# Transformer block with causal attention, gated convolution branch and gated feed-forward

A Trainium2 kernel in Tile, and a series of changes to it. Each change is traced through the code, then its result is given.

The kernel normalises the input, forms query, key and value projections, and runs a depthwise convolution branch beside causal attention before gates merge the two and a gated feed-forward network closes the block. Matrix operands are split into a rounded `hi` by ScalarE and a remainder `lo` by VectorE, and TensorE accumulates the cross products in PSUM. Most weights and some re-read activations pass through four rotating `raw` slots, the weights on into four `whi` and four `wlo` slots, while larger intermediates are spilled to DRAM tiles and fetched back. Inside `manual_schedule` blocks the listed engines keep the order of the code. Everywhere else the tracked reads, writes and slot releases, with the `issue_after` edges, order the work.

## The inputs

The reference program's inputs, by name, type and shape:

~~~text
x: float32 [1, 1024, 1024]
norm1_g: float32 [1, 1024]
w_in: float32 [1, 1024, 7168]
gate_b: float32 [1, 2048]
conv_w: float32 [1, 31, 1024]
conv_b: float32 [1, 1024]
conv_norm_g: float32 [1, 1024]
w_conv_out: float32 [1, 1024, 1024]
q_norm_g: float32 [1, 64]
k_norm_g: float32 [1, 64]
w_attn_out: float32 [1, 1024, 1024]
w_out: float32 [1, 1024, 1024]
norm2_g: float32 [1, 1024]
w_up: float32 [1, 1024, 5632]
ffn_conv_w: float32 [1, 3, 5632]
ffn_conv_b: float32 [1, 5632]
w_down: float32 [1, 2816, 1024]
~~~

## The kernel

This version passes the check below. Parts that the changes do not touch are left out, as marked.

~~~python
from collections import deque
from contextlib import ExitStack
import numpy as np
import concourse.bass as bass
import concourse.bacc as bacc
import concourse.tile as tile
from concourse import mybir
from concourse.bass_utils import run_bass_kernel_spmd
from concourse.masks import make_identity
from concourse._compat import with_exitstack
F32 = mybir.dt.float32
F32R = mybir.dt.float32r
AF = mybir.ActivationFunctionType
ALU = mybir.AluOpType
AX = mybir.AxisListType
PSUM = bass.MemoryType.PSUM
DRAM = bass.MemoryType.DRAM
P = 128
D = 1024
T = 1024
KT = D // P
H = 16
DH = 64
DFF = 2816
FT = DFF // P
CW = 31
FW = 3
EPS = 1e-6
LAG = 2
WARM = 7
FRONT = (1, 1, 0, 0, 0, 1, 0, 1)
BEHIND = (1, 1, 1, 1, 0, 1, 1, 0)
BACK = 5
PLAIN = (10, 11)
LATE = (12, 13, 14, 15)
PAIRS = ((0, 1), (2, 3), (4, 5), (6, 7), (8, 9))
COVER = 15
C_CW = 0
C_CB = C_CW + KT * CW
C_CG = C_CB + KT
C_GB = C_CG + KT
C_FW = C_GB + 2 * KT
C_FB = C_FW + 2 * FT * FW
C_QG = C_FB + 2 * FT
C_KG = C_QG + 1
C_N = C_KG + 1
@with_exitstack
def block_kernel(ctx: ExitStack, tc: tile.TileContext, x, xT, x0, g2, pack, mask,
# ... lines 49 to 51 left out
    cst = ctx.enter_context(tc.tile_pool(name="cst", bufs=1))
    wp = ctx.enter_context(tc.tile_pool(name="wp", bufs=1))
    psA = ctx.enter_context(tc.tile_pool(name="psA", bufs=2, space=PSUM))
    psB = ctx.enter_context(tc.tile_pool(name="psB", bufs=4, space=PSUM))
    dr = ctx.enter_context(tc.tile_pool(name="dr", bufs=1, space=DRAM))
    def big_ps(name):
        return psA.tile([P, T], F32, tag="A", name=name)
    def bank_ps(name):
        return psB.tile([P, 512], F32, tag="B", name=name)
    pk = cst.tile([P, C_N], F32, name="pk")
    ident = cst.tile([P, P], F32, name="ident")
    ones = cst.tile([P, P], F32, name="ones")
    mhalf = cst.tile([P, 8], F32, name="mhalf")
    qkg = cst.tile([P, 1], F32, name="qkg")
    def split(hi, lo, src):
        act.activation(hi, src, AF.Copy)
        dve.tensor_tensor(out=lo, in0=src, in1=hi.bitcast(F32), op=ALU.subtract)
    def stage(src, name):
        raw = wp.tile([P, 1024], F32, tag="raw", bufs=4, name=f"raw_{name}")
        sp.dma_start(raw.rearrange("p (a b) -> p a b", a=src.shape[1]) if len(src.shape) == 3 else raw, src)
        return raw
    def wsplit(src, name):
        hi = wp.tile([P, 1024], F32R, tag="whi", bufs=4, name=f"hi_{name}")[:, : src.shape[1]]
        lo = wp.tile([P, 1024], F32R, tag="wlo", bufs=4, name=f"lo_{name}")[:, : src.shape[1]]
        split(hi, lo, src)
        return hi, lo
    def wpiece(src, name, raw=None):
        raw = stage(src, name) if raw is None else raw
        hi, lo = wsplit(raw, name)
        if len(src.shape) == 3:
            hi = hi.rearrange("p (a b) -> p a b", a=src.shape[1])
            lo = lo.rearrange("p (a b) -> p a b", a=src.shape[1])
        return hi, lo
    def rstd_of(dst, ssq, n, tmp):
        dve.tensor_scalar(tmp, ssq, 1.0 / n, EPS, op0=ALU.mult, op1=ALU.add)
        pool.tensor_tensor(out=dst, in0=tmp, in1=mhalf[:, : tmp.shape[1]], op=ALU.pow)
# ... lines 88 to 95 left out
    def gemm_ch(ps, w, actT):
        for half in range(2):
            for _ in gemm_half(ps[:, half * 512 : half * 512 + 512], w, actT, half):
                pass
# ... lines 100 to 108 left out
    def product(o, wh, wl, bh, bl, start):
        for k in range(4):
            pe.matmul(o, wh[:, k, :], bh[:, k, :], start=(start and k == 0), stop=False, skip_group_check=not start)
            pe.matmul(o, wh[:, k, :], bl[:, k, :], start=False, stop=False, skip_group_check=not start)
            end = pe.matmul(o, wl[:, k, :], bh[:, k, :], start=False, stop=(k == 3), skip_group_check=not start)
        return end
    four = lambda t: t.rearrange("p (a b) -> p a b", b=P)
    def spill(dst, src):
        sp.dma_start(dst.bitcast(F32), src.bitcast(F32))
    def fetch(dst, src):
        sp.dma_start(dst.bitcast(F32), src.bitcast(F32))
    dq = [[dr.tile([P, 4, T], F32R, name=f"dq{i}_{a}") for a in range(2)] for i in range(2)]
    dk = [[dr.tile([P, 4, T], F32R, name=f"dk{i}_{a}") for a in range(2)] for i in range(2)]
    dv = [dr.tile([P, 8, 8, P], F32R, name=f"dv{i}") for i in range(2)]
    dh = dr.tile([P, KT, T], F32, name="dh")
    db12 = [dr.tile([P, 4, 512], F32R, name=f"db12_{i}") for i in range(2)]
    dgate = [dr.tile([P, T], F32, name=f"dgate{i}") for i in range(16)]
    da = dr.tile([P, KT, T], F32, name="da")
    dya = [dr.tile([P, T], F32, name=f"dya{i}") for i in range(8)]
    do_ = [dr.tile([P, KT, T], F32, name=f"do{i}") for i in range(2)]
    dff = [dr.tile([P, T], F32, name=f"dff{i}") for i in range(FT)]
    dx2 = [dr.tile([P, D], F32, name=f"dx2_{i}") for i in range(8)]
    dform = [[dr.tile([P, 1024], F32R, name=f"dform{f}_{i}") for i in range(7)] for f in range(3)]
    HALVES = (slice(0, 512), slice(512, 1024))
# ... lines 133 to 135 left out
    def ask_piece(hi, lo, src):
        pieces.append((hi, lo, src, count[2]))
        count[0] += 1
    half_done, highs = [], []
    def piece_low():
        while half_done:
            hi, lo, src = half_done.pop(0)
            dve.tensor_tensor(out=lo, in0=src, in1=hi.bitcast(F32), op=ALU.subtract)
            count[1] += 1
    def piece_high(age=0):
        if pieces and count[2] - pieces[0][3] >= age:
            hi, lo, src, _ = pieces.popleft()
            highs.append(act.activation(hi, src, AF.Copy))
            half_done.append((hi, lo, src))
    def one_piece():
        piece_low()
        piece_high()
        piece_low()
    def side_steps(hT, da, firsts, seconds):
        aT = []
        uses = []
        def ask_weights(src, name):
            raw = stage(src, name)
            hi = wp.tile([P, 1024], F32R, tag="whi", bufs=4, name=f"hi_{name}")
            lo = wp.tile([P, 1024], F32R, tag="wlo", bufs=4, name=f"lo_{name}")
# ... lines 161 to 168 left out
        def gate(c, half):
            def go(w):
# ... lines 171 to 181 left out
                sg = cst.tile([P, 512], F32, tag="f2", bufs=2, name=f"gs_{c}_{half}")
# ... lines 183 to 186 left out
        def conv_out(c, half):
            def go(w):
# ... lines 189 to 195 left out
                ya = cst.tile([P, 512], F32, tag="f2", bufs=2, name=f"ya_{c}_{half}")
# ... lines 197 to 215 left out
        for i, (_, n, go) in enumerate(uses):
# ... lines 217 to 227 left out
            yield from go(w)
    def load_split(dst, src, half, name, ks=range(0, KT, 2)):
        for k in ks:
            raw = stage(src[:, k : k + 2, half * 512 : half * 512 + 512], f"{name}{half}{k}")
            split(dst[0][half][:, k : k + 2, :], dst[1][half][:, k : k + 2, :],
                  raw.rearrange("p (a b) -> p a b", a=2))
    edge = ctx.enter_context(tc.tile_pool(name="edge", bufs=1, side="right"))
    edge.tile([P, 248], F32, name="edge")
    hb1_cm = tc.tile_pool(name="hb1", bufs=1, side="right", reuse_waits="tile")
    hb1 = hb1_cm.__enter__()
    def hb_tiles(pl, name):
        t = [[pl.tile([P, KT, 512], F32R, tag=f"hb{a}{h}", name=f"{name}{a}{h}") for a in range(2)]
             for h in range(2)]
        return [[t[h][a] for h in range(2)] for a in range(2)]
    p1a_cm = tc.tile_pool(name="ph1a", bufs=1, side="right")
    p1a = p1a_cm.__enter__()
    p1_cm = tc.tile_pool(name="ph1", bufs=1)
    p1 = p1_cm.__enter__()
    if True:
        t4 = lambda name, dt=F32: p1a.tile([P, 1024], dt, tag="t4", bufs=4, name=name)
        g1c = p1.tile([P, KT], F32, name="g1c")
        bias2 = p1.tile([P, KT], F32, name="bias2")
        xt_ = [[p1.tile([P, CW - 1 + T], F32, tag="apad", bufs=10, name=f"xT{half}_{i}") for i in range(4)]
# ... lines 251 to 256 left out
        raw0 = [wp.tile([P, 1024], F32, tag="raw", bufs=4, name=f"raw_gv{n}") for n in range(4)]
        def first_weights(k):
            for i, c in enumerate(sides(k)):
                sp.dma_start(of_piece(raw0, k)[:, c],
                             w_first[k].rearrange("p c -> (p c)").rearrange("(i p c) -> i p c", i=len(sides(k)), p=P)[i])
# ... lines 262 to 268 left out
        def natural(tt):
            xn[tt] = t4(f"xn_{tt}") if tt > 1 else p1.tile([P, CW - 1 + T], F32, tag="apad", bufs=10, name=f"xn_{tt}")[:, 0:T]
            return sp.dma_start(xn[tt], x[tt * P : (tt + 1) * P, :])
# ... lines 272 to 282 left out
        st1 = p1.tile([P, 2, 8], F32, name="st1")
        fr = p1.tile([P, 8], F32R, name="fr")
        ones_r = p1.tile([P, P], F32R, name="ones_r")
        def squares(tt):
            act.activation(xn[tt], xn[tt], AF.Square, accum_out=st1[:, 0, tt : tt + 1])
        def factors(half):
            c = slice(half * 4, half * 4 + 4)
            rstd_of(st1[:, 1, c], st1[:, 0, c], D, st1[:, 0, c])
# ... lines 291 to 296 left out
        def diagonals(half):
            c = slice(4 * half, 4 * half + 4)
            dgs[half] = [p1.tile([P, 527], F32R, tag="csum", bufs=1, name=f"dg_{half}")[:, 0:512],
                         p1.tile([P, T], F32R, tag="sqacc", bufs=1, name=f"dgl_{half}")[:, 0:512]]
            def diagonal(out, f):
                dve.tensor_tensor(out=out.rearrange("p (a b) -> p a b", a=4), in0=ident.unsqueeze(1).to_broadcast([P, 4, P]),
                                  in1=f.unsqueeze(2).to_broadcast([P, 4, P]), op=ALU.mult)
# ... lines 304 to 308 left out
        def high(half, k, scale=None):
            kw = {} if scale is None else {"scale": scale}
            act.activation(hT[0][half][:, k, :], xk(half, k), AF.Copy, **kw)
# ... lines 312 to 316 left out
        def raw_low(k):
            dve.scalar_tensor_tensor(out=hT[1][0][:, k, :], in0=xk(0, k), scalar=g1c[:, k : k + 1],
                                     in1=hT[0][0][:, k, :].bitcast(F32), op0=ALU.mult, op1=ALU.subtract)
        def normed(half, k):
            dve.scalar_tensor_tensor(out=xk(half, k), in0=xk(half, k), scalar=g1c[:, k : k + 1],
                                     in1=rows[half], op0=ALU.mult, op1=ALU.mult)
        def low(half, k):
            return dve.tensor_tensor(out=hT[1][half][:, k, :], in0=xk(half, k), in1=hT[0][half][:, k, :].bitcast(F32),
                              op=ALU.subtract)
        wfirst = [[wp.tile([P, 1024], F32R, tag=t, bufs=4, name=f"{t}_gv{n}") for n in range(4)] for t in ("whi", "wlo")]
# ... lines 327 to 331 left out
        glu0 = {}
        def pair(c, half, ks, passes, which):
            o = glu0[c, half][which]
            at = slice((2 * c + which) * P, (2 * c + which + 1) * P)
# ... lines 336 to 341 left out
        def padded(c):
            a = p1.tile([P, CW - 1 + T], F32, tag="apad", bufs=10, name=f"apad_{c}")
            apad.append(a.rearrange("p (s m) -> p s m", s=2))
            pool.memset(apad[c][:, :, 0:15], 0.0)
# ... lines 346 to 365 left out
        ENG = mybir.EngineType
        HH, HL, LH = ((0, 0),), ((0, 1),), ((1, 0),)
        a, b = range(4), range(4, 8)
        with tc.manual_schedule(engines={ENG.Activation, ENG.DVE, ENG.PE}):
# ... lines 370 to 415 left out
            rows[0] = p1.tile([P, T], F32, tag="sqacc", bufs=1, name="rb")[:, 0:512]
# ... lines 417 to 456 left out
        sqacc = p1.tile([P, T], F32, tag="sqacc", bufs=1, name="sqacc")
        taps = pk[:, C_CW : C_CW + KT * CW].rearrange("p (c j) -> p c j", c=KT)
        both = p1.tile([P, KT, 16], F32, name="both")
        def conv_branch():
            dve.tensor_copy(both[:, :, 0:1], taps[:, :, 0:1])
            dve.tensor_tensor(out=both[:, :, 1:16], in0=taps[:, :, 2:31:2], in1=taps[:, :, 1:30:2], op=ALU.add)
            dve.tensor_scalar(bias2, pk[:, C_CB : C_CB + KT], 2.0, None, op0=ALU.mult)
            accs = []
            for c in range(8):
                acc = p1.tile([P, CW - 1 + T], F32, tag="apad", bufs=10, name=f"cacc_{c}")[:, 0:T]
                e, s_ = acc[:, 0:512], acc[:, 512:1024]
                o = p1.tile([P, 513], F32, tag="codd", bufs=2, name=f"codd_{c}")
                z = p1.tile([P, 527], F32, tag="csum", bufs=1, name=f"csum_{c}")
                ze, zo = apad[c][:, 0], apad[c][:, 1]
                we = lambda i: taps[:, c, 2 * i : 2 * i + 1]
                wo = lambda i: taps[:, c, 2 * i + 1 : 2 * i + 2]
                ws = lambda i: both[:, c, i : i + 1]
                act.activation(e, ze[:, 0:512], AF.Identity, bias=pk[:, C_CB + c : C_CB + c + 1], scale=we(0))
                act.activation(o, zo[:, 0:513], AF.Copy, scale=wo(0))
                for out_, src, w, n in ((e, ze, we, 16), (o, zo, wo, 15), (s_, z, ws, 16)):
                    size = out_.shape[1]
                    if src is zo:
                        dve.tensor_tensor(out=z, in0=ze, in1=zo, op=ALU.add)
                        act.activation(s_, z[:, 0:512], AF.Identity, bias=bias2[:, c : c + 1], scale=ws(0))
                    for i in range(1, n):
                        dve.scalar_tensor_tensor(out=out_, in0=src[:, i : i + size], scalar=w(i), in1=out_,
                                                 op0=ALU.mult, op1=ALU.add)
                dve.tensor_tensor(out=s_, in0=s_, in1=e, op=ALU.subtract)
                dve.tensor_tensor(out=s_, in0=s_, in1=o[:, 1:513], op=ALU.subtract)
                dve.tensor_tensor(out=e, in0=e, in1=o[:, 0:512], op=ALU.add)
                accs.append(acc)
                if c == 0:
                    act.activation(sqacc, acc, AF.Square)
                    continue
                for sq, src, cs in ((z[:, 0:512], s_, slice(512, 1024)), (o[:, 0:512], e, slice(0, 512))):
                    act.activation(sq, src, AF.Square)
                    dve.tensor_tensor(out=sqacc[:, cs], in0=sqacc[:, cs], in1=sq, op=ALU.add)
            return accs
        def qkv_head(ch, tt, ps):
# ... lines 496 to 502 left out
            sq = p1a.tile([P, 512], F32, tag="sq", bufs=2, name=f"sq_{ch}_{tt}")
            ss = p1.tile([P, 8], F32, tag="ss8", bufs=2, name=f"ss8_{ch}_{tt}")
            rs = p1.tile([P, 8], F32, tag="rs8", bufs=2, name=f"rs8_{ch}_{tt}")
# ... lines 506 to 508 left out
            qn = p1a.tile([P, 512], F32, tag="qn", bufs=3, name=f"qn_{ch}_{tt}")
# ... lines 510 to 512 left out
        def qkv_tail(ch, tt, qn):
# ... lines 514 to 517 left out
            qh = p1a.tile([P, 512], F32R, tag="qh", bufs=2, name=f"qh_{ch}_{tt}")
            ql = p1a.tile([P, 512], F32R, tag="ql", bufs=2, name=f"ql_{ch}_{tt}")
            if kind == 0:
                act.activation(qh, pt, AF.Copy, scale=qkg)
                dve.scalar_tensor_tensor(out=ql, in0=pt, scalar=qkg, in1=qh.bitcast(F32),
                                         op0=ALU.mult, op1=ALU.subtract)
            else:
                split(qh, ql, pt)
            dst = dq if kind == 0 else dk
            for s, t in ((0, qh), (1, ql)):
                spill(dst[g8][s][:, :, tt * P : (tt + 1) * P], t.rearrange("p (a b) -> p a b", a=4))
        tails = []
        for ch in range(6):
            kind, g8 = ch % 3, ch // 3
            wpieces = [wpiece(w_qkv[kind * 2 + g8, :, 2 * j : 2 * j + 2, :], f"qkv{ch}_{j}") for j in range(4)]
            for tt in range(8):
                ps = bank_ps(f"qkv_{ch}_{tt}")
                gemm_tok(ps, hT, wpieces, tt)
                tails.append(qkv_head(ch, tt, ps))
                if len(tails) > LAG:
                    t = tails.pop(0)
                    if t is not None:
                        qkv_tail(*t)
        assert all(t is None for t in tails)
        p1a_cm.__exit__(None, None, None)
        pT_cm = tc.tile_pool(name="phT", bufs=1, side="right", reuse_waits="tile")
# ... lines 544 to 547 left out
        def cover(n):
            for _ in range(n):
                next(early_gates)
                one_piece()
        left = [[hT[a][0][:, 4 * i : 4 * i + 4] for a in range(2)] for i in range(2)]
        b12 = [hT[a][1][:, 0:4] for a in range(2)]
        b22 = [hT[a][1][:, 4:8] for a in range(2)]
        form = {n: [pT.tile([P, 4, 512], F32R, name=f"g{n}{a}") for a in range(2)] for n in ("t1", "t2", "t4")}
        sub, add = ALU.subtract, ALU.add
        def gate_weights(c):
            v = stage(w_ch[16 + c], f"gw{c}")
            return v, wsplit(v, f"gw{c}")
# ... lines 560 to 566 left out
        def quarter(name):
            kind = name.split("_")[0]
            if kind in ("c11", "c21"):
                return cst.tile([P, 512], F32, tag="f2", bufs=2, name=name)
            if pool2:
                return pool2[0].tile([P, 512], F32, tag="gq" if kind == "c12" else "p3", bufs=2 if kind == "c12" else 1, name=name)
            if kind == "c12":
                return p1.tile([P, 513], F32, tag="codd", bufs=2, name=name)[:, 0:512]
            return p1.tile([P, 527], F32, tag="csum", bufs=1, name=name)[:, 0:512]
        def token_forms(i):
            ks = slice(2 * i, 2 * i + 2)
            view = lambda t: t.rearrange("p (a b) -> p a b", a=2)
            load = lambda n, k, half: stage(dh[:, k + 2 * i : k + 2 * i + 2, half * 512 : half * 512 + 512], f"h{n}_{i}")
            r22, r12, r11 = (view(load(n, k, half)) for n, k, half in (("22", 4, 1), ("12", 0, 1), ("11", 0, 0)))
            r21 = form["t4"][1][:, ks]
            sp.dma_start(r21.bitcast(F32), dh[:, 4 + 2 * i : 6 + 2 * i, 0:512])
            tt = lambda o, a, b, op: dve.tensor_tensor(out=o, in0=a, in1=b, op=op)
            tt(r11, r12, r11, sub)
            tt(r12, r22, r12, sub)
            tt(r22, r22, r11, sub)
            def rounded(dst, src):
                split(dst[0][:, ks], dst[1][:, ks], src)
            rounded(b12, r12)
            rounded(form["t1"], r11)
            rounded(form["t2"], r22)
            def fourth():
                tt(r22, r21.bitcast(F32), r22, sub)
                rounded(form["t4"], r22)
            return fourth
        def conv_factors():
            pss = bank_ps("pss")
            for tt in range(8):
                pe.matmul(pss[:, tt : tt + 1], sqacc[:, tt * P : (tt + 1) * P], ones[:, 0:1], start=True, stop=True)
            rs8 = p1.tile([P, 8], F32, name="crs8")
            cs8 = p1.tile([P, 8], F32, name="css8")
            rstd_of(rs8, pss[:, 0:8], D, cs8)
            return rs8
        def conv_spread(rs8):
            dgs = p1.tile([P, CW - 1 + T], F32, tag="apad", bufs=10, name="dgs")[:, 0:T].rearrange("p (a b) -> p a b", a=8)
# ... lines 606 to 613 left out
        def conv_result(c):
            ct = conv_acc[c]
            dve.tensor_tensor(out=ct, in0=ct, in1=sqacc, op=ALU.mult)
            ordered = conv_acc[c - 2] if c > 1 else p1.tile([P, CW - 1 + T], F32, tag="apad", bufs=10, name=f"ca_{c}")[:, 0:T]
            act.activation(turns(ordered), ct.rearrange("p (s m) -> p s m", s=2), AF.Silu,
                           scale=pk[:, C_CG + c : C_CG + c + 1])
            act.dma_start(da[:, c, :], ordered)
        def head(h):
            hp, r, g8 = h // 2, (h % 2) * DH, h // 8
            q = p2.tile([P, T], F32R, tag="q", bufs=2, name=f"q_{h}")
            kh = p2.tile([P, T], F32R, tag="kh", bufs=2, name=f"kh_{h}")
            kl = p2.tile([P, T], F32R, tag="kl", bufs=2, name=f"kl_{h}")
            m = p2.tile([P, T], F32, tag="m", bufs=2, name=f"m_{h}")
            for s in range(2):
                fetch(q[s * DH : (s + 1) * DH, :], dq[g8][s][r : r + DH, hp % 4, :])
                fetch(kh[s * DH : (s + 1) * DH, :], dk[g8][0][r : r + DH, hp % 4, :])
                fetch(kl[s * DH : (s + 1) * DH, :], dk[g8][1][r : r + DH, hp % 4, :])
            sp.dma_start(m, mask[h])
            return q, kh, kl, m
        cover(COVER)
        firsts = [gate_weights(a)[1] for a, _ in PAIRS[:2]]
        N = len(PAIRS)
        raws = [{} for _ in PAIRS]
        pw = [{} for _ in PAIRS]
        tiles = {}
        tt_ = lambda o, a, b, op: dve.tensor_tensor(out=o, in0=a, in1=b, op=op)
        def load(n, which):
            raws[n][which] = stage(w_ch[16 + PAIRS[n][which]], f"g{which}_{n}")
        def sums(n):
            v, g = raws[n][0], raws[n][1]
            s = raws[n][2] = wp.tile([P, 1024], F32, tag="raw", bufs=4, name=f"gs_{n}")
            tt_(s[:, 0:512], g[:, 0:512], g[:, 512:], add)
            tt_(s[:, 512:], s[:, 0:512], v[:, 0:512], sub)
            tt_(g[:, 0:512], v[:, 0:512], g[:, 0:512], sub)
            tt_(v[:, 512:], v[:, 512:], s[:, 512:], sub)
        def parts(n, which, name):
            src = raws[n][which] if which != "s4" else raws[n][0][:, 512:]
            pw[n][name] = [four(t) for t in wsplit(src, f"{name}_{n}")]
        ENG = mybir.EngineType
        hand = {ENG.Activation, ENG.DVE, ENG.PE}
        with tc.manual_schedule(engines=hand):
            fourths = [token_forms(i) for i in range(2)]
            load(0, 0)
            load(0, 1)
            fourths[0]()
            sums(0)
            parts(0, 2, "s12")
            fourths[1]()
            parts(0, 1, "s3")
        with tc.issue_after(settled1.ins):
            conv_acc = conv_branch()
        cover(16 * len(PLAIN) - COVER)
# ... lines 666 to 668 left out
        def begun(n):
            c11[n] = quarter(f"c11_{n}")
            act.activation(c11[n], xz[n][:, 0:512], AF.Copy)
            tt_(c11[n], xz[n][:, 512:1024], c11[n], add)
            sp.dma_start(dgate[PAIRS[n][0]][:, 0:512], c11[n])
        with tc.manual_schedule(engines=hand):
            for n in range(2):
                xz[n] = gate_first(n, firsts[n])
                begun(n)
            load(1, 0)
            for n, (a, b) in enumerate(PAIRS):
                X = xz[n][:, 0:512]
                Y = bank_ps(f"gy_{n}")
                (sh, sl), (gh, gl) = pw[n]["s12"], pw[n]["s3"]
                inner = 0 < n < N - 1
                if n + 2 < N:
                    load(n + 2, 0)
                if n == 3:
                    p1_cm.__exit__(None, None, None)
                    p2_cm = tc.tile_pool(name="ph2", bufs=1, reuse_waits="tile")
                    p2 = p2_cm.__enter__()
                    pool2.append(p2)
                if n + 1 < N:
                    load(n + 1, 1)
                if n == 3:
                    tiles[0] = head(0)
                parts(n, "s4", "s4")
                if inner:
                    parts(n + 1, 0, "v")
                product(X, sh[:, 4:8], sl[:, 4:8], *form["t2"], False)
                c12 = quarter(f"c12_{n}")
                act.activation(c12, X, AF.Copy)
                product(Y, sh[:, 0:4], sl[:, 0:4], *form["t1"], True)
                p5 = quarter(f"p5_{n}")
                act.activation(p5, Y, AF.Copy)
                if n == 0:
                    rs8 = conv_factors()
                if n == 1:
                    conv_spread(rs8)
                if 0 < n < 3:
                    for c in range(4 * n - 4, 4 * n):
                        conv_result(c)
                product(X, gh[:, 0:4], gl[:, 0:4], *b12, False)
                tt_(p5, X, p5, add)
                sp.dma_start(dgate[b][:, 512:1024], p5)
# ... lines 714 to 722 left out
                else:
                    product(Y, *pw[n]["s4"], *b22, False)
                    tt_(c12, Y, c12, add)
                    if n + 1 < N:
                        parts(n + 1, 2, "s12")
                product(X, gh[:, 4:8], gl[:, 4:8], *form["t4"], False)
                c21 = quarter(f"c21_{n}")
                act.activation(c21, X, AF.Copy)
                sp.dma_start(dgate[b][:, 0:512], c21)
                if inner:
                    product(Y, *pw[n]["s4"], *b22, False)
                if n + 1 < N:
                    parts(n + 1, 1, "s3")
                if inner:
                    tt_(c12, Y, c12, add)
                sp.dma_start(dgate[a][:, 512:1024], c12)
        for i in range(2):
            fetch(b12[i], db12[i])
        pT_cm.__exit__(None, None, None)
    p2b_cm = tc.tile_pool(name="ph2b", bufs=1, side="right", reuse_waits="tile")
    p2b = p2b_cm.__enter__()
    if True:
        gates = side_steps(hT, da, (), LATE)
        vals = {}
        laid = {}
        def ready2(tag, shape, dt, bufs, name):
            return laid.pop(tag) if tag in laid else p2b.tile(shape, dt, tag=tag, bufs=bufs, name=name)
        def values(h):
            vals[h] = p2b.tile([P, 8, P], F32R, tag="v", bufs=2, name=f"v_{h}")
            fetch(vals[h], dv[h // 8][:, h % 8, :, :])
        def score(h, tiles, i):
            q, kh, kl, m = tiles
            nk = (i + 1) * P
            s = big_ps(f"s_{h}_{i}")
# ... lines 757 to 768 left out
        def powers(pt, st):
            act.activation(pt, pt, AF.Exp, bias=st[:, 0:1], scale=-1.0, accum_out=st[:, 1:2])
        def share(pt, st):
            dve.reciprocal(st[:, 2:3], st[:, 1:2])
            pool.tensor_scalar(pt, pt, st[:, 2:3], 1.0, op0=ALU.mult, op1=ALU.mult)
        def flip(h, half, pts, kt):
            q0 = max(0, kt - half * 4)
            pp = bank_ps(f"pp_{h}_{half}_{kt}")
            for qb in range(q0, 4):
                pe.transpose(pp[:, qb * P : (qb + 1) * P], pts[qb][:, kt * P : (kt + 1) * P], ident)
            ph = ready2("ph", [P, 512], F32R, 4, f"ph_{h}_{half}_{kt}")
            pl = ready2("pl", [P, 512], F32R, 4, f"pl_{h}_{half}_{kt}")
            c = slice(q0 * P, 512)
            split(ph[:, c], pl[:, c], pp[:, c])
            return kt, ph, pl, c
        outs, read_out = {}, {}
        def weigh(h, half, v, kt, ph, pl, c):
            nkt = half * 4 + 4
            if kt == 0:
                outs[h, half] = bank_ps(f"o_{h}_{half}")
            o = outs[h, half]
            pe.matmul(o[:, c], v[:, kt, :], ph[:, c], start=(kt == 0), stop=False)
            pe.matmul(o[:, c], v[:, kt, :], pl[:, c], start=False, stop=(kt == nkt - 1))
            return (h, half) if kt == nkt - 1 else None
        def result(h, half):
            r = (h % 2) * DH
            o = outs.pop((h, half))
            cs = slice(half * 512, half * 512 + 512)
            tmp = ready2("ot", [P, 512], F32, 4, f"ot_{h}_{half}")
            read_out[h, half] = act.activation(tmp, o, AF.Copy)
            for i in range(2):
                sp.dma_start(do_[i][r : r + DH, h // 2, cs], tmp[i * DH : (i + 1) * DH, :])
        def fill(n):
            for _ in range(n):
                next(gates, None)
        hb2, o_lows, settled_o = [], [], []
        def o_fetch(half, k):
            cs = slice(half * 512, half * 512 + 512)
            raw = stage(do_[0][:, k : k + 2, cs], f"o_{half}{k}").rearrange("p (a b) -> p a b", a=2)
            hi, lo = (oT[i][half][:, k : k + 2, :] for i in range(2))
            fetch(lo, do_[1][:, k : k + 2, cs])
            return raw, hi, lo
        def o_high(raw, hi, lo):
            dve.tensor_tensor(out=raw, in0=raw, in1=lo.bitcast(F32), op=ALU.add)
            act.activation(hi, raw, AF.Copy)
            o_lows.append((raw, hi, lo))
        def o_low():
            while o_lows:
                raw, hi, lo = o_lows.pop()
                settled_o.append(dve.tensor_tensor(out=lo, in0=raw, in1=hi.bitcast(F32), op=ALU.subtract))
        slots = [(h, half, n) for h in range(H) for half in range(2) for n in range(4)]
        pts = {}
        late = done = None
        values(0)
        for tag, n, dt, bufs in (("ph", 512, F32R, 4), ("pl", 512, F32R, 4),
                                 *((f"p{i}", (i + 1) * P, F32, 1) for i in (7, 6, 5, 4)), ("ot", 512, F32, 4),
                                 *((f"p{i}", (i + 1) * P, F32, 1) for i in range(4)), ("st", 32, F32, 4)):
            laid[tag] = ready2(tag, [P, n], dt, bufs, f"{tag}_first")
        ENG = mybir.EngineType
        with tc.manual_schedule(engines={ENG.Activation, ENG.DVE, ENG.PE}):
            pend = []
            for at in range(len(slots) + BACK + 1):
                count[2] += 1
                cur = slots[at] if at < len(slots) else None
                front, behind = (FRONT[at % 8], BEHIND[at % 8] ) if cur else (2, 2)
                if cur is not None:
                    h, half, n = cur
                    if (half, n) == (0, 2) and h + 1 < H:
                        tiles[h + 1] = head(h + 1)
                    if (half, n) == (1, 2) and h + 1 < H:
                        values(h + 1)
                    new = score(h, tiles[h], half * 4 + n)
                    pts[h, half, n] = new[0]
                if late is not None:
                    share(*late)
                if len(pieces) > 2:
                    piece_high(2)
                fill(front)
                flips = []
                if BACK <= at < len(slots) + BACK:
                    h, half, n = slots[at - BACK]
                    nkt = half * 4 + 4
                    row4 = [pts[h, half, i] for i in range(4)]
                    for kt in range(n * nkt // 4, (n + 1) * nkt // 4):
                        flips.append((h, half, vals[h], *flip(h, half, row4, kt)))
                for w in pend:
                    done = weigh(*w) or done
                pend = flips
                late = None
                if done is not None:
                    result(*done)
                    done = None
                if cur is not None:
                    powers(*new)
                    late = new
                if at == len(slots):
                    p2_cm.__exit__(None, None, None)
                    hb2.append(ctx.enter_context(tc.tile_pool(name="hb2a", bufs=1, reuse_waits="tile")))
                    oT = [[hb2[0].tile([P, KT, 512], F32R, tag=f"hb{a}0", name=f"oT{a}0")] for a in range(2)]
                    heads = [o_fetch(0, k) for k in range(0, KT - 2, 2)]
                if at > len(slots):
                    o_low()
                    if heads:
                        o_high(*heads.pop(0))
                if at == len(slots) + 2:
                    heads.append(o_fetch(0, KT - 2))
                piece_low()
                fill(behind)
                piece_high(2)
            for _ in gates:
                piece_low()
                piece_high()
                o_low()
                if heads:
                    o_high(*heads.pop(0))
    p2b_cm.__exit__(None, None, None)
    hb2.append(ctx.enter_context(tc.tile_pool(name="hb2b", bufs=1, reuse_waits="tile")))
    def hb2_tile(shape, dt, tag, name):
        return hb2[int(tag[3])].tile(shape, dt, tag=tag, name=name)
    p3_cm = tc.tile_pool(name="ph3", bufs=1, reuse_waits="tile")
    p3 = p3_cm.__enter__()
    if True:
        for a in range(2):
            oT[a].append(hb2_tile([P, KT, 512], F32R, f"hb{a}1", f"oT{a}1"))
        with tc.issue_after(settled_o[3].ins):
            ao_first = [wpiece(w_ao[c], f"ao{c}") for c in range(4)]
        for k in range(0, KT, 2):
            o_high(*o_fetch(1, k))
            o_low()
        mT = hb_tiles(hb1, "mT")
        gb2 = p3.tile([P, D], F32, name="gb2")
        sp.dma_start(gb2, bass.AP(tensor=g2.tensor, offset=g2.offset, ap=[[0, P], [1, D]]))
        def merge(c, w, half, between=None):
            cs = slice(half * 512, half * 512 + 512)
            gg = p3.tile([P, 3, 512], F32, tag="e", bufs=3, name=f"gg_{c}_{half}")
            ga, gb, ya = gg[:, 0], gg[:, 1], gg[:, 2]
            sp.dma_start(ga, dgate[c][:, cs])
            sp.dma_start(gb, dgate[8 + c][:, cs])
            sp.dma_start(ya, dya[c][:, cs])
            with tc.issue_after((read_out[H - 1, 1] if c or half else highs[-2]).ins):
                act.activation(ga, ga, AF.Sigmoid, bias=pk[:, C_GB + c : C_GB + c + 1])
                act.activation(gb, gb, AF.Sigmoid, bias=pk[:, C_GB + 8 + c : C_GB + 9 + c])
            dve.tensor_tensor(out=ya, in0=ya, in1=ga, op=ALU.mult)
            yp = bank_ps(f"yb_{c}_{half}")
            for _ in gemm_half(yp, w, oT, half):
                pass
            with ExitStack() as behind:
                if between is not None:
                    between(behind)
                dve.tensor_tensor(out=gb, in0=yp, in1=gb, op=ALU.mult)
                dve.tensor_tensor(out=ya, in0=ya, in1=gb, op=ALU.add)
                hi, lo = mT[0][half][:, c, :], mT[1][half][:, c, :]
                return (act.activation(hi, ya, AF.Copy),
                        dve.tensor_tensor(out=lo, in0=ya, in1=hi.bitcast(F32), op=ALU.subtract))
        def wo_piece(j, i, behind=None):
            raw = stage(w_o[j, :, 2 * i : 2 * i + 2, :], f"wo{j}_{i}")
            hi = wp.tile([P, 1024], F32R, tag="whi", bufs=4, name=f"hi_wo{j}_{i}")
            lo = wp.tile([P, 1024], F32R, tag="wlo", bufs=4, name=f"lo_wo{j}_{i}")
            high_ = act.activation(hi, raw, AF.Copy)
            low_ = dve.tensor_tensor(out=lo, in0=raw, in1=hi.bitcast(F32), op=ALU.subtract)
            if behind is not None:
                behind.enter_context(tc.issue_after(high_.ins))
                behind.enter_context(tc.issue_after(low_.ins))
            return [t.rearrange("p (a b) -> p a b", a=2) for t in (hi, lo)]
        wo_first = []
        for c0 in (0, 4):
            ws = [wpiece(w_ao[c], f"ao{c}") for c in range(c0, c0 + 4)] if c0 else ao_first
            for half in range(2):
                for c in range(c0, c0 + 4):
# ... lines 938 to 940 left out
        merge(6, ws[2], 1)
        with ExitStack() as behind:
            wo_first.append(wo_piece(0, 2, behind))
            merged = merge(7, ws[3], 1, lambda b: wo_first.append(wo_piece(0, 3, b)))
        def forms_ahead(f):
            v = stage(w_up[f], f"fv{f}")
            r = hb2_tile([P, 4, 1024], F32R, tag="hb00" if f == 2 else "hb10", name=f"formr{f}")
            if f < 2:
                g = stage(w_up[FT + f], f"fg{f}")
                t = hb2_tile([P, 4, 1024], F32R, tag=f"hb{f}1", name=f"form{f}")
            else:
                g = v
# ... lines 953 to 975 left out
        ss2 = p3.tile([P, 8, 2], F32, name="ss2")
# ... lines 977 to 987 left out
        def split_lefts():
            for kh in range(2):
                for q in (slice(0, 2), slice(2, 4)):
                    split(lefts[kh][:, 0, q, :], lefts[kh][:, 1, q, :], raws[0][:, kh, q, :])
        def wo_tile(j, tt, wpieces):
            x2 = p3.tile([P, 3, 512], F32, tag="e", bufs=3, name=f"x2_{j}_{tt}")
# ... lines 994 to 999 left out
        def wo_add(j, tt, x2, ps):
            dve.tensor_tensor(out=x2[:, j], in0=ps, in1=x2[:, j], op=ALU.add)
            sp.dma_start(dx2[tt][:, j * 512 : j * 512 + 512], x2[:, j])
            act.activation(ps, x2[:, j], AF.Square, accum_out=ss2[:, tt, j : j + 1])
        def wo_rstd(tt):
            s1 = p3.tile([P, 2], F32, tag="s1", bufs=2, name=f"s1_{tt}")
# ... lines 1006 to 1008 left out
        def wo_scaled(x2, s1):
            dve.scalar_tensor_tensor(out=x2[:, 0:3:2], in0=x2[:, 0:2], scalar=s1[:, 1:2],
                                     in1=gb2.rearrange("p (a b) -> p a b", a=2), op0=ALU.mult, op1=ALU.mult)
# ... lines 1012 to 1029 left out
        def up_weights(f):
            v = stage(w_up[f], f"uv{f}")
            return v, wsplit(v, f"uv{f}")
        def up_half(o, w, i):
            product(o, four(w[0])[:, 4 * i : 4 * i + 4], four(w[1])[:, 4 * i : 4 * i + 4], *left[i], True)
# ... lines 1035 to 1039 left out
        def up_sums(f, v):
            g = stage(w_up[FT + f], f"ug{f}")
            s = wp.tile([P, 1024], F32, tag="raw", bufs=4, name=f"s12_{f}")
# ... lines 1043 to 1051 left out
        def fetched(f, i, name):
            hi = wp.tile([P, 1024], F32R, tag="whi", bufs=4, name=f"hi_{name}{f}")
            lo = wp.tile([P, 1024], F32R, tag="wlo", bufs=4, name=f"lo_{name}{f}")
# ... lines 1055 to 1057 left out
        def fetched4(f):
            hi = wp.tile([P, 1024], F32R, tag="whi", bufs=4, name=f"hi_s4_{f}")[:, 0:512]
            lo = wp.tile([P, 1024], F32R, tag="wlo", bufs=4, name=f"lo_s4_{f}")[:, 0:512]
# ... lines 1061 to 1065 left out
        def high(n, src, q):
            act.activation(blocks[n][:, 0, :, q], src, AF.Copy)
        def low(n, src, q):
            dve.tensor_tensor(out=blocks[n][:, 1, :, q], in0=src, in1=blocks[n][:, 0, :, q].bitcast(F32), op=sub)
        ENG = mybir.EngineType
        with tc.manual_schedule(engines={ENG.Activation, ENG.DVE, ENG.PE}):
# ... lines 1072 to 1097 left out
            t1 = [view(wp.tile([P, 1024], F32, tag="raw", bufs=4, name=f"cb_t1_{i}")) for i in range(2)]
            xc = wp.tile([P, 1024], F32, tag="raw", bufs=4, name="xc")
            hb1_cm.__exit__(None, None, None)
            p4r_cm = tc.tile_pool(name="ph4r", bufs=1, side="right", reuse_waits="tile")
            p4r = p4r_cm.__enter__()
            t3 = [view(p4r.tile([P, 1024], F32, tag="st", bufs=2, name=f"cb_t3_{i}")) for i in range(2)]
            blocks = {n: p4r.tile([P, 2, 4, 512], F32R, name=f"blk_{n}") for n in ("t1", "t3", "t2")}
# ... lines 1105 to 1123 left out
            p4_cm = tc.tile_pool(name="ph4", bufs=1, reuse_waits="tile")
            p4 = p4_cm.__enter__()
            for n in ("b22", "t4"):
                blocks[n] = p4.tile([P, 2, 4, 512], F32R, name=f"blk_{n}")
# ... lines 1128 to 1148 left out
            X, Z = xz0[:, 0:512], xz0[:, 512:1024]
            Y = bank_ps("y_0")
# ... lines 1151 to 1153 left out
            p5 = cst.tile([P, 512], F32, tag="f2", bufs=2, name="p5_0")
# ... lines 1155 to 1172 left out
    if True:
# ... lines 1174 to 1186 left out
        def up_rest(f, xz, sw, gw, s4):
            u = hb2_tile([P, 4, T], F32, tag=f"hb{f % 2}0", name=f"u_{f}")
            uv, ug = u[:, 0], u[:, 1]
            p5 = cst.tile([P, 512], F32, tag="f2", bufs=2, name=f"p5_{f}")
            X, Z = xz if f == 2 else (xz[:, 0:512], xz[:, 512:1024])
            Y = bank_ps(f"y_{f}")
# ... lines 1193 to 1209 left out
        HF, G = FT // 2, 2
        groups = [range(f, min(f + G, HF)) for f in range(0, HF, G)]
        def wload(k, j, fs, pl):
            raw = pl.tile([P, G * 512], F32, tag="raw" if pl is wp else "wr", bufs=4,
# ... lines 1214 to 1243 left out
    with tc.tile_pool(name="ph5", bufs=1, reuse_waits="tile") as p5_:
        keep3 = {}
        xs_ = [big_ps(f"dx_{n}") for n in range(2)]
        X = [t[:, h * 512 : h * 512 + 512] for t in xs_ for h in range(2)]
        Y = [bank_ps(f"dy_{n}") for n in range(4)]
        def gload(k, half, fs, dst=None):
            raw = dst if dst is not None else p5_.tile([P, G * 512], F32, tag="gr", bufs=4, name=f"gr{k}{half}_{fs[0]}")
# ... lines 1251 to 1253 left out
        def gsplit(src, name):
            n = src.shape[1]
            hi = p5_.tile([P, G * 512], F32R, tag="gh", bufs=4, name=f"gh_{name}")[:, :n]
            lo = p5_.tile([P, G * 512], F32R, tag="gl", bufs=4, name=f"gl_{name}")[:, :n]
# ... lines 1258 to 1270 left out
        def residual(half, n, j):
            r = p5_.tile([P, 512], F32, tag="res", bufs=4, name=f"res_{half}_{n}_{j}")
            sp.dma_start(r, dx2[half * 4 + n][:, j * 512 : j * 512 + 512])
            return r
        def hold(name, banks, rs):
            for n in range(4):
                tt(keep3[name][n], banks[n], rs[n], add)
# ... lines 1278 to 1297 left out
        def emit(o, half, n, j, cols=slice(0, 512), queue=sp):
            queue.dma_start(out[(half * 4 + n) * P : (half * 4 + n + 1) * P, j * 512 + cols.start : j * 512 + cols.stop],
                            o[:, cols])
# ... lines 1301 to 1305 left out
        SP = 8 * 512
        kept = {n: (hb2_tile([P, SP], F32, tag=f"hb{i}0", name=f"{n}a"), p5_.tile([P, HF * 512 - SP], F32, name=f"{n}b"))
                for i, n in enumerate(("s2", "t2"))}
        def part(n, fs):
            a, b = fs[0] * 512, (fs[-1] + 1) * 512
            return kept[n][0][:, a:b] if b <= SP else kept[n][1][:, a - SP : b - SP]
# ... lines 1312 to 1382 left out
_NAMES = ["x", "xT", "x0", "g2", "pack", "mask", "w_first", "w_ch", "w_qkv", "w_co", "w_ao", "w_o", "w_up", "w_down"]
# ... lines 1384 to 1390 left out
def _layout(a):
# ... lines 1392 to 1396 left out
    pack = np.concatenate([
# ... lines 1398 to 1401 left out
        np.tile(a["q_norm_g"][0], 2)[:, None], np.tile(a["k_norm_g"][0], 2)[:, None],
# ... lines 1403 to 1423 left out
def kernel(**inputs):
    arrays = _layout(inputs)
    nc = bacc.Bacc("TRN2", target_bir_lowering=False, num_devices=1, dynamic_dma_scratch_size=1024)
    args = [nc.dram_tensor(n, arrays[n].shape, mybir.dt.from_np(arrays[n].dtype), kind="ExternalInput").ap()
            for n in _NAMES]
    out = nc.dram_tensor("out", (T, D), F32, kind="ExternalOutput").ap()
# ... lines 1430 to 1434 left out
~~~

## The check

Each version is built for the chip and then run in the instruction-level simulator with its race detector on. The run must end, and the outputs must be finite and agree with the reference within bounds. A version can fail by a data race (a PSUM bank conflict among them), a semaphore race, a deadlock, NaN or inf, wrong values, a read of memory that it has not written, or a refusal by the build. The simulator fills memory that was never written with NaN and refuses most reads of bytes that still belong to an earlier tile. Tile gives a tile its slot at its first write; tiles of one tag take their slots in the order in which the code first writes them, while other ready work may be reordered; a deadlock over slots is found when the kernel is built.

## Change 1, to the kernel above

~~~diff
--- before.py
+++ after.py
@@ -890,8 +890,7 @@
     if True:
         for a in range(2):
             oT[a].append(hb2_tile([P, KT, 512], F32R, f"hb{a}1", f"oT{a}1"))
-        with tc.issue_after(settled_o[3].ins):
-            ao_first = [wpiece(w_ao[c], f"ao{c}") for c in range(4)]
+        ao_first = [wpiece(w_ao[c], f"ao{c}") for c in range(4)]
         for k in range(0, KT, 2):
             o_high(*o_fetch(1, k))
             o_low()
~~~

The four `wpiece` calls that build `ao_first` are no longer wrapped in `tc.issue_after(settled_o[3].ins)`, so the scheduler may place their instructions earlier. Two things are to be checked: whether the `raw`, `whi` and `wlo` slots these pieces take are freed by instructions that never queue behind the pieces, and whether the `o_fetch`, `o_high` and `o_low` steps for `oT` still get their `raw` slots.

`settled_o[3]` is a `dve.tensor_tensor`, so the dropped block tied down only the four `lo` subtracts of `wsplit`; the loads and the `act.activation` copies had no edge. `raw`, `whi` and `wlo` have `bufs=4`, and tiles of a tag are first written in code order. The pieces therefore follow every tile that the attention loop and the drained `for _ in gates:` wrote. Those tiles are released by `piece_high`, `piece_low`, `o_high`, `o_low` and the readers inside `gates`, all earlier in the code and none reading a piece. A slot passes on only after these accesses, so no release queues behind a piece.

For the first half, three `o_fetch` calls stand at `at` 128 and one at 130. `o_high` runs at 129 to 132 and `o_low` at 130 to 133, which closes all four `raw` tiles. The four `o_fetch(1, k)` follow the four pieces' `raw` tiles. Each of those is released by its own copy and subtract, which need a `whi` and a `wlo` slot but nothing from `oT`. `merge` reads both only afterwards, through tracked dependencies.

Verdict: it passes the check.

Result: the version passed the check.

## Change 2, to the kernel above

~~~diff
--- before.py
+++ after.py
@@ -688,10 +688,9 @@
                     p2_cm = tc.tile_pool(name="ph2", bufs=1, reuse_waits="tile")
                     p2 = p2_cm.__enter__()
                     pool2.append(p2)
+                    tiles[0] = head(0)
                 if n + 1 < N:
                     load(n + 1, 1)
-                if n == 3:
-                    tiles[0] = head(0)
                 parts(n, "s4", "s4")
                 if inner:
                     parts(n + 1, 0, "v")
@@ -709,8 +708,9 @@
                     for c in range(4 * n - 4, 4 * n):
                         conv_result(c)
                 product(X, gh[:, 0:4], gl[:, 0:4], *b12, False)
-                tt_(p5, X, p5, add)
-                sp.dma_start(dgate[b][:, 512:1024], p5)
+                c22 = quarter(f"c22_{n}")
+                tt_(c22, X, p5, add)
+                sp.dma_start(dgate[b][:, 512:1024], c22)
                 if n + 1 < N:
                     sums(n + 1)
                 if inner:
@@ -746,7 +746,7 @@
         vals = {}
         laid = {}
         def ready2(tag, shape, dt, bufs, name):
-            return laid.pop(tag) if tag in laid else p2b.tile(shape, dt, tag=tag, bufs=bufs, name=name)
+            return laid.pop(tag) if tag in laid else (p2b if tag in ("ph", "pl", "ot") else p2).tile(shape, dt, tag=tag, bufs=bufs, name=name)
         def values(h):
             vals[h] = p2b.tile([P, 8, P], F32R, tag="v", bufs=2, name=f"v_{h}")
             fetch(vals[h], dv[h // 8][:, h % 8, :, :])
@@ -801,21 +801,25 @@
         def fill(n):
             for _ in range(n):
                 next(gates, None)
-        hb2, o_lows, settled_o = [], [], []
+        hb2, o_sums, o_highs, settled_o = [], [], [], []
         def o_fetch(half, k):
             cs = slice(half * 512, half * 512 + 512)
             raw = stage(do_[0][:, k : k + 2, cs], f"o_{half}{k}").rearrange("p (a b) -> p a b", a=2)
             hi, lo = (oT[i][half][:, k : k + 2, :] for i in range(2))
             fetch(lo, do_[1][:, k : k + 2, cs])
             return raw, hi, lo
-        def o_high(raw, hi, lo):
-            dve.tensor_tensor(out=raw, in0=raw, in1=lo.bitcast(F32), op=ALU.add)
-            act.activation(hi, raw, AF.Copy)
-            o_lows.append((raw, hi, lo))
-        def o_low():
-            while o_lows:
-                raw, hi, lo = o_lows.pop()
+        def o_step(new):
+            if o_highs:
+                raw, hi, lo = o_highs.pop()
                 settled_o.append(dve.tensor_tensor(out=lo, in0=raw, in1=hi.bitcast(F32), op=ALU.subtract))
+            if o_sums:
+                raw, hi, lo = o_sums.pop()
+                act.activation(hi, raw, AF.Copy)
+                o_highs.append((raw, hi, lo))
+            if new:
+                raw, hi, lo = new.pop(0)
+                dve.tensor_tensor(out=raw, in0=raw, in1=lo.bitcast(F32), op=ALU.add)
+                o_sums.append((raw, hi, lo))
         slots = [(h, half, n) for h in range(H) for half in range(2) for n in range(4)]
         pts = {}
         late = done = None
@@ -827,10 +831,11 @@
         ENG = mybir.EngineType
         with tc.manual_schedule(engines={ENG.Activation, ENG.DVE, ENG.PE}):
             pend = []
+            fill(1)
             for at in range(len(slots) + BACK + 1):
                 count[2] += 1
                 cur = slots[at] if at < len(slots) else None
-                front, behind = (FRONT[at % 8], BEHIND[at % 8] ) if cur else (2, 2)
+                front, behind = (FRONT[at % 8], BEHIND[at % 8] + (at == 4)) if cur else (2, 2)
                 if cur is not None:
                     h, half, n = cur
                     if (half, n) == (0, 2) and h + 1 < H:
@@ -867,9 +872,7 @@
                     oT = [[hb2[0].tile([P, KT, 512], F32R, tag=f"hb{a}0", name=f"oT{a}0")] for a in range(2)]
                     heads = [o_fetch(0, k) for k in range(0, KT - 2, 2)]
                 if at > len(slots):
-                    o_low()
-                    if heads:
-                        o_high(*heads.pop(0))
+                    o_step(heads)
                 if at == len(slots) + 2:
                     heads.append(o_fetch(0, KT - 2))
                 piece_low()
@@ -878,9 +881,7 @@
             for _ in gates:
                 piece_low()
                 piece_high()
-                o_low()
-                if heads:
-                    o_high(*heads.pop(0))
+                o_step(heads)
     p2b_cm.__exit__(None, None, None)
     hb2.append(ctx.enter_context(tc.tile_pool(name="hb2b", bufs=1, reuse_waits="tile")))
     def hb2_tile(shape, dt, tag, name):
@@ -893,8 +894,9 @@
         with tc.issue_after(settled_o[3].ins):
             ao_first = [wpiece(w_ao[c], f"ao{c}") for c in range(4)]
         for k in range(0, KT, 2):
-            o_high(*o_fetch(1, k))
-            o_low()
+            later = [o_fetch(1, k)]
+            for _ in range(3):
+                o_step(later)
         mT = hb_tiles(hb1, "mT")
         gb2 = p3.tile([P, D], F32, name="gb2")
         sp.dma_start(gb2, bass.AP(tensor=g2.tensor, offset=g2.offset, ap=[[0, P], [1, D]]))
~~~

The change calls `head(0)` earlier, writes the `p5` sum to a new `c22` tile, moves the score-row and `st` tiles to `p2`, and makes the `o` split a three-stage `o_step` with shifted fills. Two things are to be checked: whether `c22` can get its `quarter` slot while its add still reads `p5`, and whether the tiles moved to `p2` stay valid for reads after `p2_cm.__exit__`.

At `n` = 0 `pool2` is empty, because `pool2.append(p2)` runs only at `n == 3`. `quarter` sends `c11` and `c21` to `f2` and `c12` to `codd`; every other kind falls through to `tag="csum", bufs=1`. So `p5_0` and `c22_0` share one slot. `act.activation(p5, Y, AF.Copy)` is the first write of `p5_0` and takes it. The next access is `tt_(c22, X, p5, add)`, which is the last read of `p5_0` and the first write of `c22_0`.

The add cannot start until `c22_0` has the slot. The slot is not free until `p5_0` has had its last read. That read is the add. Two tiles are live in one instruction over one slot, so the circle closes. From `n` = 3 on both names take tag `p3`, again with `bufs=1`; the circle at `n` = 0 stands first.

As for `p2`, the exit is at `at` 128, while `flip` reads the rows of slots 124 to 127 at `at` 129 to 132. Those reads lie far behind the blocked add and decide nothing: the kernel cannot be scheduled past `csum`.

Verdict: it deadlocks.

Result: the version deadlocked.

~~~text
DeadlockException: Deadlock detected!
Tile c22_0_4145 (needed by I-4146, InstTensorTensor from kernel.py::639) is waiting for a slot of tag 'csum' of pool 'ph1' (bufs=1); all of that tag's slots are held by p5_0_4118.
If the tiles on a line above must be live at the same time, raise bufs= for their tag or give some of them another tag.
  line 1432, in kernel: with tile.TileContext(nc, schedule_with_timeline_sim=True) as tc:
~~~

## Change 3, to the kernel above

This one passes the check and is taken as given; a later change starts from it.

~~~diff
--- before.py
+++ after.py
@@ -801,21 +801,25 @@
         def fill(n):
             for _ in range(n):
                 next(gates, None)
-        hb2, o_lows, settled_o = [], [], []
+        hb2, o_sums, o_highs, settled_o = [], [], [], []
         def o_fetch(half, k):
             cs = slice(half * 512, half * 512 + 512)
             raw = stage(do_[0][:, k : k + 2, cs], f"o_{half}{k}").rearrange("p (a b) -> p a b", a=2)
             hi, lo = (oT[i][half][:, k : k + 2, :] for i in range(2))
             fetch(lo, do_[1][:, k : k + 2, cs])
             return raw, hi, lo
-        def o_high(raw, hi, lo):
-            dve.tensor_tensor(out=raw, in0=raw, in1=lo.bitcast(F32), op=ALU.add)
-            act.activation(hi, raw, AF.Copy)
-            o_lows.append((raw, hi, lo))
-        def o_low():
-            while o_lows:
-                raw, hi, lo = o_lows.pop()
+        def o_step(new):
+            if o_highs:
+                raw, hi, lo = o_highs.pop()
                 settled_o.append(dve.tensor_tensor(out=lo, in0=raw, in1=hi.bitcast(F32), op=ALU.subtract))
+            if o_sums:
+                raw, hi, lo = o_sums.pop()
+                act.activation(hi, raw, AF.Copy)
+                o_highs.append((raw, hi, lo))
+            if new:
+                raw, hi, lo = new.pop(0)
+                dve.tensor_tensor(out=raw, in0=raw, in1=lo.bitcast(F32), op=ALU.add)
+                o_sums.append((raw, hi, lo))
         slots = [(h, half, n) for h in range(H) for half in range(2) for n in range(4)]
         pts = {}
         late = done = None
@@ -827,10 +831,11 @@
         ENG = mybir.EngineType
         with tc.manual_schedule(engines={ENG.Activation, ENG.DVE, ENG.PE}):
             pend = []
+            fill(1)
             for at in range(len(slots) + BACK + 1):
                 count[2] += 1
                 cur = slots[at] if at < len(slots) else None
-                front, behind = (FRONT[at % 8], BEHIND[at % 8] ) if cur else (2, 2)
+                front, behind = (FRONT[at % 8], BEHIND[at % 8] + (at == 4)) if cur else (2, 2)
                 if cur is not None:
                     h, half, n = cur
                     if (half, n) == (0, 2) and h + 1 < H:
@@ -867,9 +872,7 @@
                     oT = [[hb2[0].tile([P, KT, 512], F32R, tag=f"hb{a}0", name=f"oT{a}0")] for a in range(2)]
                     heads = [o_fetch(0, k) for k in range(0, KT - 2, 2)]
                 if at > len(slots):
-                    o_low()
-                    if heads:
-                        o_high(*heads.pop(0))
+                    o_step(heads)
                 if at == len(slots) + 2:
                     heads.append(o_fetch(0, KT - 2))
                 piece_low()
@@ -878,9 +881,7 @@
             for _ in gates:
                 piece_low()
                 piece_high()
-                o_low()
-                if heads:
-                    o_high(*heads.pop(0))
+                o_step(heads)
     p2b_cm.__exit__(None, None, None)
     hb2.append(ctx.enter_context(tc.tile_pool(name="hb2b", bufs=1, reuse_waits="tile")))
     def hb2_tile(shape, dt, tag, name):
@@ -893,8 +894,9 @@
         with tc.issue_after(settled_o[3].ins):
             ao_first = [wpiece(w_ao[c], f"ao{c}") for c in range(4)]
         for k in range(0, KT, 2):
-            o_high(*o_fetch(1, k))
-            o_low()
+            later = [o_fetch(1, k)]
+            for _ in range(3):
+                o_step(later)
         mT = hb_tiles(hb1, "mT")
         gb2 = p3.tile([P, D], F32, name="gb2")
         sp.dma_start(gb2, bass.AP(tensor=g2.tensor, offset=g2.offset, ap=[[0, P], [1, D]]))
~~~

## Change 4, to the kernel above

~~~diff
--- before.py
+++ after.py
@@ -577,22 +577,18 @@
             ks = slice(2 * i, 2 * i + 2)
             view = lambda t: t.rearrange("p (a b) -> p a b", a=2)
             load = lambda n, k, half: stage(dh[:, k + 2 * i : k + 2 * i + 2, half * 512 : half * 512 + 512], f"h{n}_{i}")
-            r22, r12, r11 = (view(load(n, k, half)) for n, k, half in (("22", 4, 1), ("12", 0, 1), ("11", 0, 0)))
-            r21 = form["t4"][1][:, ks]
-            sp.dma_start(r21.bitcast(F32), dh[:, 4 + 2 * i : 6 + 2 * i, 0:512])
+            r22, r12, r11, r21 = (load(n, k, half) for n, k, half in (("22", 4, 1), ("12", 0, 1), ("11", 0, 0), ("21", 4, 0)))
             tt = lambda o, a, b, op: dve.tensor_tensor(out=o, in0=a, in1=b, op=op)
-            tt(r11, r12, r11, sub)
-            tt(r12, r22, r12, sub)
-            tt(r22, r22, r11, sub)
+            tt(r22, r22, r12, sub)
+            tt(r12, r12, r11, sub)
+            tt(r11, r22, r11, add)
             def rounded(dst, src):
-                split(dst[0][:, ks], dst[1][:, ks], src)
-            rounded(b12, r12)
-            rounded(form["t1"], r11)
-            rounded(form["t2"], r22)
-            def fourth():
-                tt(r22, r21.bitcast(F32), r22, sub)
-                rounded(form["t4"], r22)
-            return fourth
+                split(dst[0][:, ks], dst[1][:, ks], view(src))
+            rounded(b12, r22)
+            rounded(form["t1"], r12)
+            tt(r21, r21, r11, sub)
+            rounded(form["t2"], r11)
+            return lambda: rounded(form["t4"], r21)
         def conv_factors():
             pss = bank_ps("pss")
             for tt in range(8):
@@ -652,13 +648,13 @@
         ENG = mybir.EngineType
         hand = {ENG.Activation, ENG.DVE, ENG.PE}
         with tc.manual_schedule(engines=hand):
-            fourths = [token_forms(i) for i in range(2)]
+            token_forms(0)()
+            fourth = token_forms(1)
             load(0, 0)
             load(0, 1)
-            fourths[0]()
             sums(0)
             parts(0, 2, "s12")
-            fourths[1]()
+            fourth()
             parts(0, 1, "s3")
         with tc.issue_after(settled1.ins):
             conv_acc = conv_branch()
~~~

The change loads `r21` into a fourth `raw` tile, reorders the in-place arithmetic of `token_forms`, and finishes the first call before the second begins. Two things are to be checked: whether `raw`, with `bufs=4`, can serve all four loads of each call and then `load(0, 0)`, `load(0, 1)` and `gs_0` before `fourth()`, and whether `b12`, `t1`, `t2` and `t4` receive the same combinations as before.

`raw` has four slots, and `token_forms(0)()` fills them with `r22`, `r12`, `r11` and `r21`. The kernel above needs all four too, in `sums(0)`, for the second call's `r22`, the two weights and `gs_0`, so no tile of earlier code keeps one through this block. Its own lines make the last reads: `rounded(b12, r22)`, `rounded(form["t1"], r12)`, `rounded(form["t2"], r11)` and, through the immediate call, the `t4` split of `r21`. The second call's four loads so wait only on earlier code. That call's body releases three slots again and keeps `r21`. `load(0, 0)`, `load(0, 1)` and `gs_0` in `sums(0)` take those three. Live before `fourth()` are `r21`, two weights and `gs_0`: four tiles in four slots. `fourth()` writes `form["t4"]` and asks for no `raw` slot.

The first subtract leaves `r22 - r12`, which `b12` receives. `r12` becomes `r12 - r11` while `r11` is still as loaded, and goes to `t1`. Then `r11` becomes `r22 - r12 + r11`, for `t2`. The old lines reached that as `r22 - (r12 - r11)`, the same sum up to rounding. `r21` minus it goes to `t4`, from the same `dh[:, 4 + 2 * i : 6 + 2 * i, 0:512]`.

Verdict: it passes the check.

Result: the version passed the check.

## Change 5, on top of change 3

~~~diff
--- before.py
+++ after.py
@@ -577,22 +577,18 @@
             ks = slice(2 * i, 2 * i + 2)
             view = lambda t: t.rearrange("p (a b) -> p a b", a=2)
             load = lambda n, k, half: stage(dh[:, k + 2 * i : k + 2 * i + 2, half * 512 : half * 512 + 512], f"h{n}_{i}")
-            r22, r12, r11 = (view(load(n, k, half)) for n, k, half in (("22", 4, 1), ("12", 0, 1), ("11", 0, 0)))
-            r21 = form["t4"][1][:, ks]
-            sp.dma_start(r21.bitcast(F32), dh[:, 4 + 2 * i : 6 + 2 * i, 0:512])
+            r22, r12, r11, r21 = (load(n, k, half) for n, k, half in (("22", 4, 1), ("12", 0, 1), ("11", 0, 0), ("21", 4, 0)))
             tt = lambda o, a, b, op: dve.tensor_tensor(out=o, in0=a, in1=b, op=op)
-            tt(r11, r12, r11, sub)
-            tt(r12, r22, r12, sub)
-            tt(r22, r22, r11, sub)
+            tt(r22, r22, r12, sub)
+            tt(r12, r12, r11, sub)
+            tt(r11, r22, r11, add)
             def rounded(dst, src):
-                split(dst[0][:, ks], dst[1][:, ks], src)
-            rounded(b12, r12)
-            rounded(form["t1"], r11)
-            rounded(form["t2"], r22)
-            def fourth():
-                tt(r22, r21.bitcast(F32), r22, sub)
-                rounded(form["t4"], r22)
-            return fourth
+                split(dst[0][:, ks], dst[1][:, ks], view(src))
+            rounded(b12, r22)
+            rounded(form["t1"], r12)
+            tt(r21, r21, r11, sub)
+            rounded(form["t2"], r11)
+            return lambda: rounded(form["t4"], r21)
         def conv_factors():
             pss = bank_ps("pss")
             for tt in range(8):
@@ -652,13 +648,13 @@
         ENG = mybir.EngineType
         hand = {ENG.Activation, ENG.DVE, ENG.PE}
         with tc.manual_schedule(engines=hand):
-            fourths = [token_forms(i) for i in range(2)]
+            token_forms(0)()
+            fourth = token_forms(1)
             load(0, 0)
             load(0, 1)
-            fourths[0]()
             sums(0)
             parts(0, 2, "s12")
-            fourths[1]()
+            fourth()
             parts(0, 1, "s3")
         with tc.issue_after(settled1.ins):
             conv_acc = conv_branch()
~~~

On the version with `o_step`, the change stages `r21` in `raw` instead of `form["t4"][1]`, rewrites the differences in `token_forms`, and completes the first call at once. Two things are to be checked: whether each in-place `tt` reads its operands before they are overwritten, so all four forms keep their values, and whether every `raw` slot needed ahead of `fourth()` is released without waiting on `fourth()`.

Call the loaded blocks A22, A12, A11 and A21. `tt(r22, r22, r12, sub)` reads A22 and A12 and overwrites only A22, leaving A22 - A12. `tt(r12, r12, r11, sub)` still finds A12 and A11 and leaves A12 - A11. `tt(r11, r22, r11, add)` adds A11 to the first difference, giving A22 - A12 + A11. `b12` and `t1` are split from the two differences, then `tt(r21, r21, r11, sub)` subtracts the third value from A21, and `t2` and `t4` follow. The version it starts from computes A22 - (A12 - A11) for `t2` and A21 minus that for `t4`, so the four forms agree up to rounding.

There are four `raw` slots, and `sums(0)` in the version it starts from already needs all of them, so no tile of earlier code keeps one through this block. The first call is completed by `token_forms(0)()`, so the last reads of all its tiles stand in the code ahead of the second call's loads. In the second call `r22`, `r12` and `r11` end with the splits into `b12`, `t1` and `t2`, all ahead of `fourth()`. Their three slots serve `load(0, 0)`, `load(0, 1)` and `gs_0`, and `r21` keeps the fourth. `fourth()` therefore blocks none of them.

Verdict: it passes the check.

Result: the version passed the check.
